# Rescheduling of the expert-mixing tail: step and top-k placement, gate-chunk loads moved from the sync engine to GpSimd, and a smaller wait before the one-hot tables are built

A Trainium2 kernel in raw Bass, reviewed for correctness before it was run.

## The reference

~~~python
import jax, jax.numpy as jnp
from jax import lax
import numpy as np
D_MODEL = 1024
BATCH = 1
SEQ = 128
DEPTH = 1
DEC_BATCH = 1
DEC_SEQ = 512
PAST_LEN = 128
GRID_W = 64
EPS = 1e-6
FOURIER_GROUPS = 8
FOURIER_GROUP_DIM = 128
FOURIER_DIM = FOURIER_GROUPS * FOURIER_GROUP_DIM
D_INNER = 2 * D_MODEL
HEAD_DIM = 64
N_HEADS = D_INNER // HEAD_DIM
N_GROUPS = 4
HEADS_PER_GROUP = N_HEADS // N_GROUPS
D_STATE = 128
GN = N_GROUPS * D_STATE
CONV_DIM = D_INNER + 2 * GN
CONV_W = 5
CHUNK = 128
COL_Z = FOURIER_DIM
COL_XBC = COL_Z + D_INNER
COL_DT = COL_XBC + CONV_DIM
COL_GATE = COL_DT + 2 * N_HEADS
D_IN_PROJ = COL_GATE + 2 * D_MODEL
PEER_HEADS = 8
N_KEYS = 128
N_EXPERTS = N_KEYS * N_KEYS
D_KEY = 256
HALF_KEY = D_KEY // 2
TOPK = 16
TOKEN_BLOCK = 128
kernel_name = 'hybrid_fnet_ssd_peer_diffusion_step'
def _rmsnorm(x, w):
    xf = x.astype(jnp.float32)
    y = xf * lax.rsqrt(jnp.mean(xf * xf, axis=-1, keepdims=True) + EPS)
    return (y * w.astype(jnp.float32)).astype(x.dtype)
def _grid_posemb(rows, dtype):
    r = jnp.repeat(jnp.arange(rows, dtype=jnp.float32), GRID_W)
    col = jnp.tile(jnp.arange(GRID_W, dtype=jnp.float32), rows)
    quarter = D_MODEL // 4
    omega = 1.0 / (10000.0 ** (jnp.arange(quarter, dtype=jnp.float32) / quarter))
    ar = r[:, None] * omega
    ac = col[:, None] * omega
    return jnp.concatenate([jnp.sin(ar), jnp.cos(ar), jnp.sin(ac), jnp.cos(ac)], axis=-1).astype(dtype)
def _fourier_mix(u):
    b, L, _ = u.shape
    ug = u.astype(jnp.float32).reshape(b, L, FOURIER_GROUPS, FOURIER_GROUP_DIM)
    f = jnp.fft.fft2(ug, axes=(1, 3), norm='ortho').real
    return f.reshape(b, L, FOURIER_DIM).astype(u.dtype)
def _centred_dwconv(u, w, bias):
    pad = CONV_W // 2
    L = u.shape[1]
    up = jnp.pad(u, ((0, 0), (pad, pad), (0, 0)))
    out = bias
    for k in range(CONV_W):
        out = out + up[:, k:k + L] * w[k]
    return out
def _ssd_scan(x, dt_raw, Bm, Cm, a_log, dt_bias, d_skip, h0):
    f32 = jnp.float32
    b, L = x.shape[:2]
    nc = L // CHUNK
    dt = jax.nn.softplus(dt_raw.astype(f32) + dt_bias.astype(f32))
    dA = dt * (-jnp.exp(a_log.astype(f32)))
    xf = x.astype(f32)
    xc = (xf * dt[..., None]).reshape(b, nc, CHUNK, N_GROUPS, HEADS_PER_GROUP, HEAD_DIM)
    dAc = dA.reshape(b, nc, CHUNK, N_GROUPS, HEADS_PER_GROUP)
    Bc = Bm.astype(f32).reshape(b, nc, CHUNK, N_GROUPS, D_STATE)
    Cc = Cm.astype(f32).reshape(b, nc, CHUNK, N_GROUPS, D_STATE)
    cs = jnp.cumsum(dAc, axis=2)
    lower = jnp.tril(jnp.ones((CHUNK, CHUNK), dtype=bool))[:, :, None, None]
    seg = cs[:, :, :, None] - cs[:, :, None, :]
    decay_in = jnp.exp(jnp.where(lower, seg, -jnp.inf))
    cb = jnp.einsum('bclgn,bcsgn->bclsg', Cc, Bc)
    y_diag = jnp.einsum('bclsg,bclsgr,bcsgrp->bclgrp', cb, decay_in, xc)
    decay_to_end = jnp.exp(cs[:, :, -1:] - cs)
    chunk_states = jnp.einsum('bctgn,bctgr,bctgrp->bcgrpn', Bc, decay_to_end, xc)
    chunk_decay = jnp.exp(cs[:, :, -1])
    def carry_state(h, inp):
        st, dec = inp
        return h * dec[..., None, None] + st, h
    h_init = h0.astype(f32).reshape(b, N_GROUPS, HEADS_PER_GROUP, HEAD_DIM, D_STATE)
    h_last, h_enter = lax.scan(carry_state, h_init,
                               (jnp.moveaxis(chunk_states, 1, 0), jnp.moveaxis(chunk_decay, 1, 0)))
    h_enter = jnp.moveaxis(h_enter, 0, 1)
    y_off = jnp.einsum('bctgn,bcgrpn,bctgr->bctgrp', Cc, h_enter, jnp.exp(cs))
    y = (y_diag + y_off).reshape(b, L, N_HEADS, HEAD_DIM) + d_skip.astype(f32)[:, None] * xf
    return y, h_last.reshape(b, N_HEADS, HEAD_DIM, D_STATE)
def _ssd_branch(u_z, u_xbc, u_dt, w_conv, b_conv, a_log, dt_bias, d_skip, w_norm, h0):
    b, L = u_xbc.shape[:2]
    xbc = jax.nn.silu(_centred_dwconv(u_xbc, w_conv, b_conv))
    x = xbc[..., :D_INNER].reshape(b, L, N_HEADS, HEAD_DIM)
    Bm = xbc[..., D_INNER:D_INNER + GN].reshape(b, L, N_GROUPS, D_STATE)
    Cm = xbc[..., D_INNER + GN:].reshape(b, L, N_GROUPS, D_STATE)
    rev = lambda t: jnp.flip(t, axis=1)
    y_f, h_f = _ssd_scan(x, u_dt[..., :N_HEADS], Bm, Cm, a_log[0], dt_bias[0], d_skip[0], h0[:, 0])
    y_b, h_b = _ssd_scan(rev(x), rev(u_dt[..., N_HEADS:]), rev(Bm), rev(Cm),
                         a_log[1], dt_bias[1], d_skip[1], h0[:, 1])
    y = (y_f + rev(y_b)).reshape(b, L, D_INNER)
    y = _rmsnorm(y * jax.nn.silu(u_z.astype(jnp.float32)), w_norm).astype(u_z.dtype)
    return y, jnp.stack([h_f, h_b], axis=1)
def _token_mixer(h, h0, w_in, w_conv, b_conv, a_log, dt_bias, d_skip, ssd_norm, w_fourier, w_ssd_out, w_out):
    b, L, _ = h.shape
    proj = h @ w_in
    a_out = _fourier_mix(proj[..., :FOURIER_DIM]) @ w_fourier
    s_y, h_fin = _ssd_branch(proj[..., COL_Z:COL_XBC], proj[..., COL_XBC:COL_DT], proj[..., COL_DT:COL_GATE],
                             w_conv, b_conv, a_log, dt_bias, d_skip, ssd_norm, h0)
    b_out = s_y @ w_ssd_out
    gates = jax.nn.sigmoid(proj[..., COL_GATE:].astype(jnp.float32)).reshape(b, L, 2, D_MODEL)
    merged = (gates[:, :, 0] * a_out.astype(jnp.float32) + gates[:, :, 1] * b_out.astype(jnp.float32)).astype(h.dtype)
    return merged @ w_out, h_fin
def _peer(h, w_query, sub_keys, expert_u, expert_v):
    shape = h.shape
    blocks = h.reshape(-1, TOKEN_BLOCK, D_MODEL)
    def block_fn(xb):
        t = xb.shape[0]
        q = (xb @ w_query).reshape(t, PEER_HEADS, 2, HALF_KEY)
        s = jnp.einsum('thik,hink->thin', q, sub_keys).astype(jnp.float32)
        v_half, i_half = lax.top_k(s, TOPK)
        cand = (v_half[:, :, 0, :, None] + v_half[:, :, 1, None, :]).reshape(t, PEER_HEADS, TOPK * TOPK)
        cand_idx = (i_half[:, :, 0, :, None] * N_KEYS + i_half[:, :, 1, None, :]).reshape(t, PEER_HEADS, TOPK * TOPK)
        top_v, top_pos = lax.top_k(cand, TOPK)
        idx = jnp.take_along_axis(cand_idx, top_pos, axis=-1)
        g = jax.nn.softmax(top_v, axis=-1)
        u = expert_u[idx]
        act = jax.nn.gelu(jnp.einsum('thkd,td->thk', u, xb).astype(jnp.float32))
        v = expert_v[idx]
        return jnp.einsum('thk,thkd->td', (g * act).astype(xb.dtype), v)
    return lax.map(block_fn, blocks).reshape(shape)
def _layer(x, cond, h0, lw):
    (w_ada, b_ada, n_mix_pre, n_mix_post, n_ffn_pre, n_ffn_post, w_in, w_conv, b_conv, a_log, dt_bias,
     d_skip, ssd_norm, w_fourier, w_ssd_out, w_out, peer_query, peer_sub_keys, peer_u, peer_v) = lw
    m = jax.nn.silu(cond.astype(jnp.float32)) @ w_ada.astype(jnp.float32) + b_ada.astype(jnp.float32)
    m = m.astype(x.dtype)[:, None, :]
    shift1, scale1, gate1, shift2, scale2, gate2 = jnp.split(m, 6, axis=-1)
    h = _rmsnorm(x, n_mix_pre) * (1 + scale1) + shift1
    mix, h_fin = _token_mixer(h, h0, w_in, w_conv, b_conv, a_log, dt_bias, d_skip, ssd_norm,
                              w_fourier, w_ssd_out, w_out)
    x = x + gate1 * _rmsnorm(mix, n_mix_post)
    h = _rmsnorm(x, n_ffn_pre) * (1 + scale2) + shift2
    x = x + gate2 * _rmsnorm(_peer(h, peer_query, peer_sub_keys, peer_u, peer_v), n_ffn_post)
    return x, h_fin
def setup_inputs(seed: int = 0) -> dict:
    key = jax.random.key(seed)
    ks = jax.random.split(key, 32)
    f32 = jnp.float32
    nrm = lambda k, shape, s: jax.random.normal(k, shape, f32) * s
    dt0 = jnp.exp(jax.random.uniform(ks[14], (DEPTH, 2, N_HEADS), f32, np.log(1e-3), np.log(1e-1)))
    return {
        'x_prompt': nrm(ks[0], (BATCH, SEQ, D_MODEL), 1.0),
        'x_sample': nrm(ks[1], (DEC_BATCH, DEC_SEQ, D_MODEL), 1.0),
        'state_ssd': nrm(ks[2], (DEC_BATCH, DEPTH, 2, N_HEADS, HEAD_DIM, D_STATE), 0.1),
        'c': nrm(ks[3], (DEC_BATCH, D_MODEL), 1.0),
        'c_ctx': nrm(ks[4], (D_MODEL,), 1.0),
        'w_ada': nrm(ks[5], (DEPTH, D_MODEL, 6 * D_MODEL), 0.3 * D_MODEL ** -0.5),
        'b_ada': nrm(ks[6], (DEPTH, 6 * D_MODEL), 0.02),
        'norm_mix_pre': 1.0 + nrm(ks[7], (DEPTH, D_MODEL), 0.02),
        'norm_mix_post': 1.0 + nrm(ks[8], (DEPTH, D_MODEL), 0.02),
        'norm_ffn_pre': 1.0 + nrm(ks[9], (DEPTH, D_MODEL), 0.02),
        'norm_ffn_post': 1.0 + nrm(ks[10], (DEPTH, D_MODEL), 0.02),
        'w_in': nrm(ks[11], (DEPTH, D_MODEL, D_IN_PROJ), D_MODEL ** -0.5),
        'w_conv': nrm(ks[12], (DEPTH, CONV_W, CONV_DIM), CONV_W ** -0.5),
        'b_conv': nrm(ks[13], (DEPTH, CONV_DIM), 0.02),
        'a_log': jnp.log(jax.random.uniform(ks[15], (DEPTH, 2, N_HEADS), f32, 1.0, 16.0)),
        'dt_bias': dt0 + jnp.log(-jnp.expm1(-dt0)),
        'd_skip': 1.0 + nrm(ks[16], (DEPTH, 2, N_HEADS), 0.1),
        'ssd_norm': 1.0 + nrm(ks[17], (DEPTH, D_INNER), 0.02),
        'w_fourier': nrm(ks[18], (DEPTH, FOURIER_DIM, D_MODEL), FOURIER_DIM ** -0.5),
        'w_ssd_out': nrm(ks[19], (DEPTH, D_INNER, D_MODEL), D_INNER ** -0.5),
        'w_out': nrm(ks[20], (DEPTH, D_MODEL, D_MODEL), D_MODEL ** -0.5),
        'peer_query': nrm(ks[21], (DEPTH, D_MODEL, PEER_HEADS * D_KEY), D_MODEL ** -0.5),
        'peer_sub_keys': nrm(ks[22], (DEPTH, PEER_HEADS, 2, N_KEYS, HALF_KEY), HALF_KEY ** -0.5),
        'peer_u': nrm(ks[23], (DEPTH, N_EXPERTS, D_MODEL), D_MODEL ** -0.5),
        'peer_v': nrm(ks[24], (DEPTH, N_EXPERTS, D_MODEL), D_MODEL ** -0.5),
    }
def reference(x_prompt, x_sample, state_ssd, c, c_ctx, w_ada, b_ada, norm_mix_pre, norm_mix_post,
              norm_ffn_pre, norm_ffn_post, w_in, w_conv, b_conv, a_log, dt_bias, d_skip, ssd_norm,
              w_fourier, w_ssd_out, w_out, peer_query, peer_sub_keys, peer_u, peer_v):
    rows = x_sample.shape[1] // GRID_W
    ctx = x_prompt
    lat = x_sample + _grid_posemb(rows, x_sample.dtype)[None]
    zero_state = jnp.zeros((x_prompt.shape[0], 2, N_HEADS, HEAD_DIM, D_STATE), jnp.float32)
    ctx_states = []
    for l in range(DEPTH):
        lw = (w_ada[l], b_ada[l], norm_mix_pre[l], norm_mix_post[l], norm_ffn_pre[l], norm_ffn_post[l],
              w_in[l], w_conv[l], b_conv[l], a_log[l], dt_bias[l], d_skip[l], ssd_norm[l],
              w_fourier[l], w_ssd_out[l], w_out[l], peer_query[l], peer_sub_keys[l], peer_u[l], peer_v[l])
        ctx, h_ctx = _layer(ctx, c_ctx[None, :], zero_state, lw)
        ctx_states.append(h_ctx.astype(x_prompt.dtype))
        lat, _ = _layer(lat, c, state_ssd[:, l], lw)
    y_prompt = ctx
    y_sample = lat
    new_state_ssd = jnp.stack(ctx_states, axis=1)
    return (y_prompt, y_sample, new_state_ssd)
_drawn_inputs = setup_inputs
def setup_inputs(seed=0):
    import zlib
    import numpy as np
    out = dict(_drawn_inputs(seed))
    spreads = {}
    factors = {'state_ssd': 3.555,
     'norm_mix_post': 4.766,
     'norm_ffn_post': 8.0,
     'd_skip': 2.868,
     'ssd_norm': 4.597}
    for name, (base, spread) in spreads.items():
        noise = np.random.default_rng([zlib.crc32(name.encode()), seed]).standard_normal(out[name].shape)
        drawn = base * np.exp(spread * noise) if base else spread * noise
        out[name] = __import__('jax').numpy.asarray(drawn.astype(out[name].dtype))
    for name, factor in factors.items():
        out[name] = (out[name] * factor).astype(out[name].dtype)
    return out
~~~

## The kernel before

This version passed the check below.

Parts that the change does not touch are left out, as marked.

~~~python
from contextlib import ExitStack, contextmanager
import numpy as np
import concourse.bass as bass
from concourse import mybir
from concourse.bass import ds
F32 = mybir.dt.float32
BF16 = mybir.dt.bfloat16
U32 = mybir.dt.uint32
I32 = mybir.dt.int32
ACT = mybir.ActivationFunctionType
ALU = mybir.AluOpType
AX = mybir.AxisListType
P = 128
D = 1024
KT = D // P
NT = 5
LAT = (NT - 1) * P
TOK = NT * P
HEADS, HD, NG = 32, 64, 4
HG = HEADS // NG
GC = HG * HD
DI = HEADS * HD
TAPS = 5
COL_Z, COL_X = 1024, 3072
COL_B, COL_C = COL_X + DI, COL_X + DI + NG * P
COL_DT = COL_X + DI + 2 * NG * P
COL_GATE = COL_DT + 2 * HEADS
D_IN = COL_GATE + 2 * D
PH, TOPK, NKEY = 8, 16, 128
EPS = 1e-6
GELU_C, GELU_A = float(np.sqrt(2 / np.pi)), 0.044715
NEG = -1e30
LOWEST = -3.0e38
NS = NT * PH
SH1, SC1, GA1, SH2, SC2, GA2 = range(6)
JOB_ADA, JOB_XBC, JOB_U, JOB_TAIL = 0, 12, 20, 22
CTX, LAT4 = (0,), (1, 2, 3, 4)
STAGES = ("GB0", "SO0", "SO1", "GB1", "SO2", "SO3", "WO0", "WO1")
TAIL = ([("c", n) for n in ("Z0", "Z1", "Z2", "Z3", "FO0", "FO1", "GA0", "GA1") + STAGES]
# ... lines 40 to 42 left out
TILES = {"c": CTX, "l": LAT4}
JOB = {job: JOB_TAIL + i for i, job in enumerate(TAIL)}
# ... lines 45 to 51 left out
Q = product_numbers()
# ... lines 53 to 61 left out
G = gate_numbers()
def g_end(who, name):
    return G[who, name] + len(TILES[who])
SQ_Y = {(0, j): j + 1 for j in range(4)}
SQ_Y.update({(t, j): 8 + 4 * j + t - 1 for j in range(4) for t in LAT4})
SQ_M = {(0, 0): 5, (0, 1): 6}
SQ_X = {0: 7}
WO_ORDER = (3, 4, 1, 2)
for n_, t_ in enumerate(WO_ORDER):
    SQ_M[t_, 0], SQ_M[t_, 1], SQ_X[t_] = 24 + 3 * n_, 25 + 3 * n_, 26 + 3 * n_
ROOT_Y = {"c": 1, "l": 4}
ROOT_M, ROOT_N = {0: 2}, {0: 3}
# ... lines 74 to 80 left out
XB_UNITS = 7
EVEN = LAT // 2 + 1
LEAD = 20
CSTEPS = PH * TOPK + LEAD
WITH = {"FO1": (1, 1, 1, 1), "GA0": (1, 1, 1, 1), "GA1": (1, 1, 1, 1), "Z0": (2, 2, 2, 2), "Z1": (2, 2, 2, 2),
        "Z2": (2, 2, 2, 2), "Z3": (2, 2, 2, 2), "GB0": (3, 3, 3, 3), "SO0": (2, 2, 2, 2), "SO1": (2, 2, 2, 2),
        "GB1": (3, 3, 3, 3), "SO2": (2, 2, 2, 2), "SO3": (2, 2, 2, 2), "WO0": (2, 2, 2, 2), "WO1": (2, 2, 2, 2)}
TOPS_AT = {2: 2, 8: 3, 14: 4, 20: 5, 26: 6, 32: 7}
# ... lines 89 to 98 left out
GATES, GATES_DONE, STEPS_DONE = gates_before()
PICKS = PH * TOPK
APART, WHOLE = (1, 2), (3, 4)
GATHERED = 3 * PICKS
APART_LEAD = 40
V_ROWS, U_ROWS, LATE_ROWS = (0, 1, 2, 3), (4, 5, 6, 7), (6, 7, 8, 9)
def row_slot(kind, k):
    j = k - PICKS
    if kind == "u":
        if j < 0:
            return U_ROWS[k % 4]
        return (U_ROWS + V_ROWS)[j % 8] if j < 32 else LATE_ROWS[j % 4]
    late = k - (GATHERED - APART_LEAD)
    return V_ROWS[k % 4] if late < 0 else (V_ROWS + LATE_ROWS)[late % 8]
ROW_ORDER = ([row for j in range(PICKS + LEAD) for row in [("u", j)] * (j < PICKS) + [("v", j - LEAD)] * (j >= LEAD)]
             + [row for j in range(2 * PICKS + APART_LEAD)
                for row in [("u", PICKS + j)] * (j < 2 * PICKS) + [("v", PICKS + j - APART_LEAD)] * (j >= APART_LEAD)])
def turns(slots):
    seen, number, before = {}, [], []
    for k, slot in enumerate(slots):
        before.append(seen.get(slot, (0, None))[1])
        seen[slot] = (seen.get(slot, (0, None))[0] + 1, k)
        number.append(seen[slot][0])
    return number, before
ROW_TURN, ROW_BEFORE = turns([row_slot(kind, k) for kind, k in ROW_ORDER])
ROW_NUMBER = {row: n for n, row in enumerate(ROW_ORDER)}
ASTEPS = 2 * PICKS + APART_LEAD
CTX_BESIDE = (5, 5, 5, 5, 4, 4, 0, 0)
APART_BESIDE = (0, 0, 0, 0, 0, 8, 8, 8)
APART_TOP_BESIDE = {3: 0, 5: 1, 7: 2}
APART_TOP_AT = {16 * n - 9: n for n in range(3, 2 * PH)}
APART_EARLY = 34
SOFTMAX_AT = 8
UNITS = 64
UNIT = 4
HOTS = 4
APART_BUILD = [int(u % 6 == 1) for u in range(UNITS)]
APART_BETWEEN = 104
HALF = NKEY // 2
FIRST_ORDER = list(range(0, 32)) + list(range(56, 64)) + list(range(32, 56))
SECOND_ORDER = list(range(HALF))
NSLOT = 6
BLOCKS = ([("u", i) for i in FIRST_ORDER]
          + [blk for i in SECOND_ORDER for blk in (("v", i), ("u", HALF + i))]
          + [("v", HALF + i) for i in SECOND_ORDER])
B_SLOT = ([n % NSLOT for n in range(HALF)] + [n % NSLOT for n in range(2 * HALF)] + [n % NSLOT for n in range(HALF)])
B_TURN, B_BEFORE = turns(B_SLOT)
B_NUMBER = {blk: n for n, blk in enumerate(BLOCKS)}
U_ORDER = FIRST_ORDER + [HALF + i for i in SECOND_ORDER]
S_NUMBER = {i: n for n, i in enumerate(U_ORDER)}
def after_step(n):
    return 16 * n + 24
START_1 = sum(APART_BESIDE) + APART_EARLY
START_BETWEEN = START_1 + sum(APART_BUILD)
START_LAST = START_BETWEEN + APART_BETWEEN
def gates_of_apart():
    at = {}
    for n in range(2 * PH):
        step = after_step(n)
        if step < START_1:
            where = ("first", 54 + 4 * n)
        elif step < START_BETWEEN:
            where = ("build", (step - START_1) * UNITS // sum(APART_BUILD))
        elif step < START_LAST:
            where = ("between", (step - START_BETWEEN) * HALF // APART_BETWEEN)
        else:
            where = ("last",)
        at.setdefault(where, []).append(PH + n)
    return at
APART_GATES = gates_of_apart()
GROUPS, IN_GROUP = 8, 2 * P // 8
CHUNK = 4
MULT_LAG = 20
def mults_at():
    at = {}
    for n in range(HALF):
        at.setdefault(START_BETWEEN + (MULT_LAG + n) * APART_BETWEEN // HALF, []).append(n)
    return at
MULTS_AT = mults_at()
GATE_BANKS = (6, 7, 0, 1, 2, 3)
NORM_STEP = max(PICKS + APART_LEAD, START_LAST)
NORM_TOPS = PH + min(n for j, n in APART_TOP_AT.items() if j > NORM_STEP)
RESULT_1_AT = NORM_STEP + 8
BESIDE = {2: 3, 5: 4, 8: 5}
THIRDS = (0, 3, 6, KT)
COPY_AT = {u + 1: i for u, i in BESIDE.items()}
CONV_AT = {2: 2, 4: 3, 7: 4}
SILU_AT = {1: 0, 2: 1, 3: 2, 5: 3, 8: 4}
FOURIER_BESIDE = {0: 3, 1: 4, 2: 5, 3: 6, 4: 7, 6: 8, 8: 9}
TURN = (4, 3, 2, 1, 0)
STATES = [(1, 4), (1, 3), (1, 2), (1, 0), (0, 0), (0, 1), (0, 2), (0, 3)]
def loaded(n):
    slot, turn = n % 2, n // 2
    extra = 0
    if slot == 1 and n >= JOB_XBC:
        extra = min((n - JOB_XBC) // 2 + 1, NG)
    return 16 * (turn + 1 + extra)
# ... lines 196 to 213 left out
def layer_kernel(nc, a, outs):
    y_out, st_out = outs
    with ExitStack() as ctx:
        def sb(name, shape, dt=F32):
            return ctx.enter_context(nc.sbuf_tensor(name, shape, dt))
        def sem(name):
            return ctx.enter_context(nc.semaphore(name))
        bank = [ctx.enter_context(nc.psum_tensor(f"bank{i}", [P, 512], F32)) for i in range(8)]
# ... lines 222 to 241 left out
        KB = 256
        arena = sb("arena", [P, 200 * KB])
        def at(kb, n):
            o = int(kb * KB)
            assert o + n <= 200 * KB, (kb, n)
            return arena[:, o:o + n]
# ... lines 248 to 253 left out
        Y = Yf.rearrange("p (j t c) -> p j t c", j=4, t=NT)
# ... lines 255 to 260 left out
        BT, CT = at(114.5, TOK), at(117, TOK)
# ... lines 262 to 266 left out
        H = at(165.75, 8 * 512).rearrange("p (d s c) -> p d s c", d=2, s=4)
# ... lines 268 to 275 left out
        FT = at(158, KT * TOK).rearrange("p (k t) -> p k t", k=KT)
# ... lines 277 to 331 left out
        staged = [at(20 + 8 * i, HALF * IN_GROUP).rearrange("p (i t) -> p i t", i=HALF) for i in range(2)]
        gates_in = [at(131.25 + 4 * i, GROUPS * CHUNK * IN_GROUP).rearrange("p (g i t) -> p g i t", g=GROUPS, i=CHUNK)
                    for i in range(2)]
        blocks = [at(20 + 4 * i, D) for i in range(NSLOT)]
        Aw = at(44, HALF * 2 * P).rearrange("p (i t) -> p i t", i=HALF)
        def entries(which, n, count=1):
# ... lines 338 to 340 left out
        IDX, DTAB, WTAB = range(3)
# ... lines 342 to 356 left out
        S = {}
        def s(name):
            if name not in S:
                S[name] = sem(name)
            return S[name]
        NAMES = ("consts_in x_in pos_in w_free tm_full tm_free tr_full tr_free cond_ready ada_rows ada_done coef_ready "
# ... lines 363 to 368 left out
                 "vc_used pv_done out_ready out_done ew_done gw_done tw_full tw_out ieq_done ihot_done jhot_done "
                 "g_full g_done gs_staged gm_done s_full s_out av_done dve act waited")
        for nm in NAMES.split():
            s(nm)
        w_in = [sem("w_slot0_in"), sem("w_slot1_in")]
        row_in = [sem(f"row_slot{i}_in") for i in range(10)]
        staged_out = [sem(f"staged_slot{i}_out") for i in range(2)]
        gates_sem = [sem(f"gates_slot{i}_in") for i in range(2)]
        b_in = [sem(f"block_slot{i}_in") for i in range(NSLOT)]
        gates_far = nc.dram_tensor("gates_far", (GROUPS, P, HALF * IN_GROUP), F32).ap()
        block = ctx.enter_context(nc.Block())
        win = a["w_in"].rearrange("(k p) n -> p k n", p=P)
        CONSTS = ["shp", "sel", "cond", "ada_b", "norms", "ssd_norm", "conv_w", "conv_b", "a_log", "dt_bias", "d_skip"]
        def wait_alone(eng, semaphore, value):
            eng.wait_ge(semaphore, value)
            if not isinstance(value, int):
                eng.sem_inc(s("waited"), 1)
        @block.sync
        def _(sp):
# ... lines 388 to 394 left out
            def load(n, src, cols, first=False, k=KT, off=0):
                if not first:
                    wait_alone(sp, s("w_free"), n - 1)
                dst = ring[n % 2 if isinstance(n, int) else load.slot]
                dst = dst.rearrange("p (k c) -> p k c", k=k)[:, :, off:off + cols]
                sp.dma_start(dst, src).then_inc(w_in[n % 2 if isinstance(n, int) else load.slot], 16)
            wada = a["w_ada"].rearrange("(k p) n -> p k n", p=P)
            load(0, wada[:, :, 0:512], 512, True)
# ... lines 403 to 436 left out
            def slot_free(n):
# ... lines 438 to 440 left out
                who, name = TAIL[n - 2 - JOB_TAIL]
                if name[0] == "Q" and who == "c":
                    sp.wait_ge(s("ch_full"), 6 * NG + int(name[1]) + 1)
                elif name[0] == "Q":
                    sp.wait_ge(s("fq_full"), 8 * int(name[1]) + 8)
                elif who == "l" and name[:2] == "WO":
                    sp.wait_ge(s("tm_full"), q_end("l", "WO1"))
                else:
                    sp.wait_ge(s("tm_full"), q_end(who, name))
            def load_tail(who, name):
                n, j = JOB[who, name], int(name[-1])
                slot_free(n)
                wide = slice(512 * j, 512 * j + 512)
# ... lines 454 to 482 left out
            load_tail("l", "WO1")
            sp.wait_ge(s("tr_full"), T_ML + 8)
            sp.dma_start(pos1, a["pos"].rearrange("(t p) c -> p t c", p=P)).then_inc(s("pos1_in"), 16)
            load_tail("l", "Q0")
            load_tail("l", "Q1")
            sp.wait_ge(s("tm_full"), q_end("l", "WO1"))
            sp.dma_start(keys_l, a["keys"]).then_inc(s("keys_l_in"), 16)
            load_tail("l", "Q2")
            load_tail("l", "Q3")
            def block_free(n):
                before = B_BEFORE[n]
                if before is None:
                    last = {JOB["l", f"Q{j}"] % 2: j for j in range(4)}
                    sp.wait_ge(s("fq_full"), 8 * last[0 if n < 4 else 1] + 8)
                    return
                kind, i = BLOCKS[before]
                if kind == "u":
                    sp.wait_ge(s("s_full"), S_NUMBER[i] + 1)
                else:
                    sp.wait_ge(s("av_done"), i + 1)
            def load_block(n):
                kind, i = BLOCKS[n]
                block_free(n)
                if HALF <= n < HALF + NSLOT and B_SLOT[n] >= 4:
                    sp.wait_ge(s("g_full"), UNITS)
                src = a["peer_ut"][i] if kind == "u" else a["peer_v"][NKEY * i:NKEY * i + NKEY, :]
                sp.dma_start(blocks[B_SLOT[n]], src).then_inc(b_in[B_SLOT[n]], 16)
            far = gates_far.rearrange("g p (i t) -> p g i t", i=HALF)
            def load_gates(c):
                if c >= 2:
                    sp.wait_ge(s("gm_done"), CHUNK * (c - 1))
                sp.dma_start(gates_in[c % 2], far[:, :, CHUNK * c:CHUNK * c + CHUNK, :]).then_inc(gates_sem[c % 2], 16)
            for n in range(HALF):
                load_block(n)
            for q in range(GROUPS):
                sp.wait_ge(s("gs_staged"), (IN_GROUP // UNIT) * (q + 1))
                sp.dma_start(gates_far[q], staged[q % 2].rearrange("p i t -> p (i t)")).then_inc(staged_out[q % 2], 16)
            for q in range(2):
                sp.wait_ge(staged_out[q], 8 * GROUPS)
            chunks = iter(range(HALF // CHUNK))
            for n in range(HALF, len(BLOCKS)):
                load_block(n)
                passed = (n - HALF) // 2 if n < 3 * HALF else HALF + (n - 3 * HALF) // 2
                if n == HALF + NSLOT:
                    load_gates(next(chunks))
                    load_gates(next(chunks))
                if n % 2 and passed >= MULT_LAG + 7 and (passed - MULT_LAG - 7) % CHUNK == 0:
                    c = next(chunks, None)
                    if c is not None:
                        load_gates(c)
            for c in chunks:
                load_gates(c)
            sp.wait_ge(s("out_done"), 16 * NT)
            sp.wait_ge(s("cst_out"), NG * 32 + 16)
        @block.tensor
        def _(pe):
            for nm in ("y_full",):
                pe.nop().then_inc(s(nm), 1)
            mm = nc.tensor.matmul
            def need(n):
                pe.wait_ge(w_in[n % 2], loaded(n))
            pe.wait_ge(s("cond_ready"), 1)
            pe.wait_ge(s("consts_in"), 16 * len(CONSTS))
            def ada_rows(n, slot, first=False):
                pe.wait_ge(w_in[slot], (n - slot) * 8 + 16)
                if not first:
                    pe.wait_ge(s("ada_rows"), n - 1)
                w = ring[slot].rearrange("p (k c) -> p k c", k=KT)
                for k in range(KT):
                    last = mm(bank[slot][0:2, :], cond[:, k, :], w[:, k, :], start=(k == 0), stop=(k == KT - 1))
                last.then_inc(s("w_free"), 1)
            ada_rows(0, 0, True)
            ada_rows(1, 1, True)
            with pe.Fori(1, 6) as i:
                ada_rows(i * 2, 0)
                ada_rows(i * 2 + 1, 1)
            for m in range(48):
                if m % 4 == 0:
                    pe.wait_ge(s("ada_rows"), m // 4 + 1)
                last = nc.tensor.transpose(bank[7][:, 2 * m:2 * m + 2], adar[0:2, m * P:(m + 1) * P], ident[0:2, 0:2])
            last.then_inc(s("ada_done"), 1)
            def transpose_unit(u, blocks, bk=None):
                if not isinstance(u, int) or u >= 2:
                    pe.wait_ge(s("tr_free"), u - 1)
                b = bank[5 + (u % 2 if bk is None else bk)]
                for i, blk in enumerate(blocks):
                    last = nc.tensor.transpose(b[:, i * P:(i + 1) * P], blk, ident)
# ... lines 570 to 575 left out
            def xbc_tile(g, i, thirds=(0, 1, 2)):
# ... lines 577 to 579 left out
                if i == 4:
                    pe.wait_ge(w_in[1], g * 32 + loaded(JOB_XBC + 1))
                if thirds[0] == 0 and (i or not isinstance(g, int)):
                    pe.wait_ge(s("ch_free"), g * 6 + i)
                w = ring[i // 4].rearrange("p (k c) -> p k c", k=KT)
# ... lines 585 to 628 left out
            def scan_group(g, overlap):
# ... lines 630 to 671 left out
                for u in range(2 * NT):
                    c, hq = divmod(u, 2)
                    if u + 1 < 2 * NT:
                        decay_rows(u + 1)
                    if overlap and u < 9:
                        xbc_tile(g + 1, 3 + u // 3, (u % 3,))
                    if not overlap and u in FOURIER_BESIDE:
                        beside(FOURIER_BESIDE[u])
                    if c and not hq:
                        pe.wait_ge(s("cb_done"), g + 1)
                        pe.wait_ge(s("y_free"), g * NT + c + 1)
# ... lines 683 to 686 left out
                    pe.wait_ge(s("m_done"), g * 10 + u + 1)
                    if c >= 2 and not hq:
                        pe.wait_ge(s("y_free"), g * NT + c)
                    for j in range(4):
# ... lines 691 to 861 left out
            def queries(half, pair):
                n = query_unit(half, pair)
                if half % 4 == 0 and pair == 0:
                    need(JOB["l", f"Q{half // 4}"])
                if n >= 4:
# ... lines 867 to 899 left out
            def s_block(i):
                n, number = S_NUMBER[i], B_NUMBER["u", i]
                pe.wait_ge(b_in[B_SLOT[number]], 16 * B_TURN[number])
                if n >= 2:
                    pe.wait_ge(s("s_out"), n - 1)
                ut = blocks[B_SLOT[number]].rearrange("p (k j) -> p k j", k=KT)
                for k in range(KT):
                    last = mm(bank[4 + n % 2][:, 0:2 * P], ut[:, k, :], h2Tp[1][:, k, :], start=(k == 0), stop=(k == KT - 1))
                last.then_inc(s("s_full"), 1)
            def turn_tables():
                pe.wait_ge(s("gw_done"), 1)
# ... lines 911 to 924 left out
            def v_block(i):
                number = B_NUMBER["v", i]
                pe.wait_ge(b_in[B_SLOT[number]], 16 * B_TURN[number])
                if i >= HALF:
                    pe.wait_ge(s("gm_done"), i - HALF + 1)
                v = blocks[B_SLOT[number]]
                for t in range(2):
# ... lines 932 to 941 left out
            for u in range(UNITS):
                build_unit(u)
            pe.wait_ge(s("g_done"), UNITS)
            pe.wait_ge(s("gs_staged"), UNITS)
            for i in SECOND_ORDER:
                v_block(i)
# ... lines 948 to 951 left out
        def _(act):
            A = nc.scalar.activation
# ... lines 954 to 1005 left out
            def scan_exps(g, overlap):
# ... lines 1007 to 1019 left out
                for e in range(20):
# ... lines 1021 to 1034 left out
                    if not overlap and e == 1:
                        take_fourier(1)
                    if not overlap and d and u == 0:
                        take_fourier(2)
                    if not overlap and d and u - 1 in FOURIER_BESIDE:
                        take_fourier(FOURIER_BESIDE[u - 1])
            for i in range(6):
# ... lines 1042 to 1052 left out
            def square(n, src, col, dst=None):
                if n >= 3:
                    act.wait_ge(s("sq_done"), n - 2)
                A(dump[n % 2] if dst is None else dst, src, ACT.Square, accum_out=stat[:, col:col + 1]).then_inc(s("sq_done"), 1)
            def root(cols, n):
                act.wait_ge(s("var"), n)
# ... lines 1059 to 1074 left out
            def take_wo(who, name, t, i):
                j = int(name[-1])
                q = out_product(t, j) if t else Q[who, name]
                act.wait_ge(s("tm_full"), q + 1)
# ... lines 1079 to 1259 left out
            def take_s(n, i):
                act.wait_ge(s("s_full"), n + 1)
                if i >= HALF:
                    act.wait_ge(s("av_done"), i - HALF + 1)
# ... lines 1264 to 1285 left out
            def take_gates(u):
                first = UNIT * u % IN_GROUP
                if not first and u * UNIT >= 2 * IN_GROUP:
                    act.wait_ge(staged_out[u * UNIT // IN_GROUP % 2], 16 * (u * UNIT // IN_GROUP // 2))
                act.wait_ge(s("g_done"), u + 1)
                A(staged[u * UNIT // IN_GROUP % 2][:, :, first:first + UNIT],
# ... lines 1292 to 1299 left out
            for u in range(HOTS):
                weigh_i(u)
            for u in range(UNITS):
                take_gates(u)
                if u + HOTS < UNITS:
                    weigh_i(u + HOTS)
                for item in APART_GATES.get(("build", u), []):
# ... lines 1307 to 1336 left out
            store(2, 5)
        @block.gpsimd
        def _(pool):
            TT = nc.gpsimd.tensor_tensor
            with pool.Fori(0, NG) as g:
                x8 = [xtok[:, c, :].rearrange("p (r w) -> p r w", r=HG) for c in range(NT)]
                pool.wait_ge(s("tabs_ready"), 1)
                wait_alone(pool, s("y_full"), g * 10 + 1)
                for k, (d, c) in enumerate(STATES):
                    if k < 4:
                        wait_alone(pool, s("tr_free"), g * XB_UNITS + T_XB + TURN.index(c) + 1)
                    TT(xd[:, k, :].rearrange("p (r w) -> p r w", r=HG), x8[c],
                       dtd[:, c, ds(g * HG + 32 * d, HG)].unsqueeze(2).broadcast_to([P, HG, HD]),
                       ALU.mult).then_inc(s("xd_ready"), 1)
                def decay_dt(u):
                    c, hq = divmod(u, 2)
                    wait_alone(pool, s("e_done"), g * 20 + 2 * u + 2)
                    eb = Ee[:, 2 * (u % 2) + 1]
                    TT(eb, eb, dt_[:, c, ds(g * HG + 32 + 4 * hq, 4)].unsqueeze(2).broadcast_to([P, 4, P]),
                       ALU.mult).then_inc(s("eb_ready"), 1)
                def x_skip(c):
                    wait_alone(pool, s("y_free"), g * NT + c + 1)
                    TT(xD.rearrange("p (r w) -> p r w", r=HG), x8[c],
                       dsum[:, ds(g * HG, HG)].unsqueeze(2).broadcast_to([P, HG, HD]),
# ... lines 1361 to 1365 left out
            def row_free(kind, k):
                before = ROW_BEFORE[ROW_NUMBER[kind, k]]
                if before is not None:
                    kind_before, k_before = ROW_ORDER[before]
                    pool.wait_ge(s("u_used" if kind_before == "u" else "vc_used"), k_before + 1)
            def u_row(k):
                row_free("u", k)
                slot = row_slot("u", k)
                nc.gpsimd.indirect_dma_start(
                    rowbuf[slot], None, a["peer_u"],
                    bass.IndirectOffsetOnAxis(ap=entries(IDX, k), axis=0)).then_inc(row_in[slot], 16)
            def v_row(k):
                row_free("v", k)
                slot = row_slot("v", k)
                nc.gpsimd.indirect_dma_start(
                    rowbuf[slot], None, a["peer_v"],
                    bass.IndirectOffsetOnAxis(ap=entries(IDX, k), axis=0)).then_inc(row_in[slot], 16)
            pool.wait_ge(s("sc_free"), 4)
            for j in range(CSTEPS):
                if j < PICKS:
                    if j % TOPK == 0:
                        pool.wait_ge(s("topk_done"), j // TOPK + 1)
                    u_row(j)
                if j == LEAD - 1:
                    pool.wait_ge(s("tm_full"), q_end("l", "FO1"))
                if j >= LEAD:
                    v_row(j - LEAD)
            asteps = iter(range(ASTEPS))
            def rows_of_apart(n):
                for _ in range(n):
                    j = next(asteps, None)
                    if j is None:
                        return
                    if j < 2 * PICKS:
                        if j % TOPK == 0:
                            pool.wait_ge(s("topk_done"), PH + j // TOPK + 1)
                        if j == 32:
                            pool.wait_ge(s("out_done"), 16)
                        u_row(PICKS + j)
                    if j >= APART_LEAD:
                        v_row(PICKS + j - APART_LEAD)
            rows_of_apart(START_1)
            def gate_block(n):
                pool.wait_ge(s("s_out"), HALF + n + 1)
                pool.wait_ge(gates_sem[n // CHUNK % 2], 16 * (n // CHUNK // 2 + 1))
                part = Aw[:, n, :].rearrange("p (g t) -> p g t", g=GROUPS)
                TT(part, part, gates_in[n // CHUNK % 2][:, :, n % CHUNK, :], ALU.mult).then_inc(s("gm_done"), 1)
            rows_of_apart(START_BETWEEN - START_1)
            for j in range(START_BETWEEN, ASTEPS):
                rows_of_apart(1)
                for n in MULTS_AT.get(j, []):
                    gate_block(n)
        @block.vector
        def _(dve):
            for nm in ("y_free",):
                dve.nop().then_inc(s(nm), 1)
            V = nc.vector
            TT, TS, STT, CP = V.tensor_tensor, V.tensor_scalar, V.scalar_tensor_tensor, V.tensor_copy
            ch = Chain(dve, s("dve"))
            def rstd(cols, n, std_sem, var_sem, turn=1):
                TS(cols, cols, 1.0 / n, EPS, ALU.mult, ALU.add).then_inc(s(var_sem), 1)
                dve.wait_ge(s(std_sem), turn)
            dve.wait_ge(s("consts_in"), 16 * len(CONSTS))
            CP(identb[:], ident)
            CP(selb[:], sel[:])
            CP(iota16[:], shp[:, 6, 0:TOPK])
            V.memset(eps[:], EPS)
            CP(maskb[:], shp[:, 4:6, :]).then_inc(s("identb_ready"), 1)
            TT(dsum[:], hrow[:, 2, 0:HEADS], hrow[:, 2, HEADS:], ALU.add)
            dve.wait_ge(s("x_in"), 16 * NT)
            dve.wait_ge(s("pos_in"), 64)
            for t in range(1, NT):
                TT(x0[:, t, :], x0[:, t, :], pos0[:, t - 1, :], ALU.add).then_inc(s("x_ready"), 1)
            dve.wait_ge(s("ssq1"), NT)
            rstd(stat[:, 0:NT], D, "std1", "var1")
            ch(V.reciprocal(stat[:, 0:NT], stat[:, 0:NT]))
            dve.wait_ge(s("x_ready"), NT - 1)
            for t in range(NT):
                TS(x0[:, t, :], x0[:, t, :], stat[:, t:t + 1], None, ALU.mult).then_inc(s("xn_ready"), 1)
            dve.wait_ge(s("ada_done"), 1)
# ... lines 1446 to 1472 left out
            STT(tmp, v, -1.0, v, ALU.mult, ALU.min).then_inc(s("v_ready"), 1)
            TS(dt_, v, 0.0, None, ALU.max)
            ch(TS(hrow[:, 0, :], hrow[:, 0, :], -1.0, None, ALU.mult))
            dve.wait_ge(s("softp"), 1)
# ... lines 1477 to 1508 left out
            def scan_group(g, overlap):
# ... lines 1510 to 1524 left out
                for k, (d, c) in enumerate(STATES):
# ... lines 1526 to 1532 left out
                    else:
                        dve.wait_ge(s("st_full"), g * 8 + k + 1)
                        CP(cst[:, d, :], bank[k % 2][:, :]).then_inc(s("st_free"), 1)
                    if k == 2 and overlap:
                        convolve(g + 1, 1)
                def chunk_out(c):
# ... lines 1539 to 1551 left out
                for u in range(2 * NT):
# ... lines 1553 to 1560 left out
                    TT(Mm[:, u % 2], ef, cbT[:, c, :].unsqueeze(1).broadcast_to([P, 4, P]),
                       ALU.mult).then_inc(s("m_done"), 1)
                    if not hq:
                        if c:
                            chunk_out(c - 1)
                    if overlap and u in CONV_AT:
                        convolve(g + 1, CONV_AT[u])
                chunk_out(NT - 1)
# ... lines 1569 to 1590 left out
            def merge(who, name):
                j = int(name[-1])
                for i, t in enumerate(TILES[who]):
                    n = G[who, name] + i
# ... lines 1595 to 1604 left out
            def rstd_y(first, end, turn):
                dve.wait_ge(s("sq_done"), max(SQ_Y[t, 3] for t in range(first, end)))
                cols = stat[:, 30 + first:30 + end]
                ch(V.tensor_reduce(cols, stat[:, 10 + 4 * first:10 + 4 * end].rearrange("p (t j) -> p t j", j=4), AX.X, ALU.add))
# ... lines 1609 to 1624 left out
            def best16(vals, idx, src, src2):
                ch(V.max(vals[:, 0:8], src))
                V.max_index(idx[:, 0:8], vals[:, 0:8], src)
                ch(V.match_replace(src2, vals[:, 0:8], src, LOWEST))
                ch(V.max(vals[:, 8:16], src2))
                ch(V.max_index(idx[:, 8:16], vals[:, 8:16], src2))
            def top(item):
# ... lines 1632 to 1646 left out
                best16(tv, tp, cand, cand2)
                over = entries(DTAB, item * TOPK, TOPK) if t not in WHOLE else d_w[:, t - 3, TOPK * h:TOPK * h + TOPK]
                TS(over, tv, tv[:, 0:1], None, ALU.subtract)
                TS(tij[:, 0:16], tp, 4, None, ALU.logical_shift_right)
# ... lines 1651 to 1690 left out
            def context_step(j):
                if j < PH * TOPK:
                    u_dot(j)
                if LEAD - 1 <= j < CSTEPS - 1 and j % TOPK == LEAD - 1 - TOPK:
                    weights(j // TOPK - 1)
                    dve.wait_ge(s("w_done"), j // TOPK)
                if j >= LEAD:
                    v_add(j - LEAD)
                if j in TOPS_AT:
                    top(TOPS_AT[j])
            steps = iter(range(CSTEPS))
            def context_steps(n):
                for _ in range(n):
                    j = next(steps, None)
                    if j is not None:
                        context_step(j)
            def beside(who, name, i):
# ... lines 1708 to 1761 left out
            for n, t in enumerate(WO_ORDER):
# ... lines 1763 to 1765 left out
                make_h2(t, mix(t), h2a[:, t - 1, :] if t in APART else mix(t))
            asteps = iter(range(ASTEPS))
            def apart_steps(n):
                for _ in range(n):
                    j = next(asteps, None)
                    if j is None:
                        return
                    if j < 2 * PICKS:
                        u_dot(PICKS + j)
                    if j >= APART_LEAD:
                        if j % TOPK == APART_LEAD % TOPK:
                            weights(PH + (j - APART_LEAD) // TOPK)
                        v_add(PICKS + j - APART_LEAD)
                    if j in APART_TOP_AT:
                        if APART_TOP_AT[j] == NORM_TOPS - PH:
                            dve.wait_ge(s("pv_done"), 2)
                        top(PH + APART_TOP_AT[j])
                    if j == ASTEPS - 8:
                        results_whole()
                    if j == RESULT_1_AT:
                        result(1, pv_a[0], row(3, 1), 2, 1)
            def result(t, pv, gain, done, n):
                dve.wait_ge(s("pv_done"), done)
                ch(V.reciprocal(pstat[:, n, 2:3], pstat[:, n, 1:2]))
                ch(STT(pv, pv, pstat[:, n, 2:3], gain, ALU.mult, ALU.mult))
                TT(x1(t), pv, x1(t), ALU.add).then_inc(s("out_ready"), 1)
            def results_whole():
                for t in WHOLE:
                    dve.wait_ge(s("pv_done"), 2 + t)
                    ch(V.reciprocal(pstat[:, t, 2:3], pstat[:, t, 3:4]))
                    for half in range(2):
                        part = slice(512 * half, 512 * half + 512)
                        ch(STT(pv_a[0][:, part], bank[2 * (t - 3) + half][:, :], pstat[:, t, 2:3], row(3, 1)[:, part],
                               ALU.mult, ALU.mult))
                    TT(x1(t), pv_a[0], x1(t), ALU.add).then_inc(s("out_ready"), 1)
            def weigh_whole():
                dve.wait_ge(s("ew_done"), 1)
                by_head = d_w.rearrange("p t (h k) -> p (t h) k", h=PH)
                ch(V.tensor_reduce(sums_w, by_head, AX.X, ALU.add))
                ch(V.reciprocal(sums_w, sums_w))
                TT(by_head, by_head, sums_w.unsqueeze(2).broadcast_to([P, 2 * PH, TOPK]), ALU.mult).then_inc(s("gw_done"), 1)
            def equal(u):
                if u >= HOTS:
                    dve.wait_ge(s("g_full"), u - HOTS + 1)
                for w, hot, done in ((0, hot_i, "ieq_done"), (1, hot_j, "jhot_done")):
                    if w and u < HOTS:
                        dve.wait_ge(s("s_full"), HALF)
                    TT(hot[u % HOTS], iota.unsqueeze(1).broadcast_to([P, UNIT, P]),
                       turned_w[:, w, UNIT * u:UNIT * u + UNIT].unsqueeze(2).broadcast_to([P, UNIT, P]),
                       ALU.is_equal).then_inc(s(done), 1)
            def gate_unit(u):
                dve.wait_ge(s("g_full"), u + 1)
                if u == 0:
                    dve.wait_ge(s("s_out"), HALF)
                part = Aw[:, :, UNIT * u:UNIT * u + UNIT]
                TT(part, part, bank[GATE_BANKS[u % 6]][:, :].rearrange("p (t i) -> p i t", t=UNIT)[:, 0:HALF, :],
                   ALU.mult).then_inc(s("g_done"), 1)
            def build():
                for u in range(HOTS):
                    equal(u)
                for u in range(UNITS):
                    apart_steps(APART_BUILD[u])
                    gate_unit(u)
                    if u + HOTS < UNITS:
                        equal(u + HOTS)
            context_steps(4)
            for h in range(PH):
                top(3 * PH + h)
                top(4 * PH + h)
                context_steps(CTX_BESIDE[h])
                if h in APART_TOP_BESIDE:
                    top(PH + APART_TOP_BESIDE[h])
                if h == 6:
                    result(0, pv_c, row(3, 0), 1, 0)
                apart_steps(APART_BESIDE[h])
            apart_steps(SOFTMAX_AT)
            weigh_whole()
            apart_steps(APART_EARLY - SOFTMAX_AT)
            dve.wait_ge(s("tw_out"), 1)
            build()
# ... lines 1846 to 1892 left out
def kernel(**inputs):
# ... lines 1894 to 1897 left out
    args = {k: nc.dram_tensor(f"in_{k}", v.shape, mybir.dt.from_np(v.dtype), kind="ExternalInput").ap()
            for k, v in arrays.items()}
    outs = (nc.dram_tensor("y_out", (TOK, D), F32, kind="ExternalOutput").ap(),
            nc.dram_tensor("state_out", (2, P, DI), F32, kind="ExternalOutput").ap())
# ... lines 1902 to 1907 left out
~~~

## The change

The change rebalances the last phase. More per-token row steps (15 instead of 11) run inside the 64-unit gate build, and fewer run ahead of it. Each top-k of the apart tiles in `APART_TOP_AT` moves five steps earlier, so the row gathers have their indices in time. The reload of gate chunks from `gates_far` moves to the GpSimd queue, next to the multiplies that consume them, so in its second block loop the sync engine only streams expert blocks. The Vector engine also starts the second one-hot table as soon as the block slots under it are free, without waiting for the whole first half.

~~~diff
--- before.py
+++ after.py
@@ -125,15 +125,15 @@
 ASTEPS = 2 * PICKS + APART_LEAD
 CTX_BESIDE = (5, 5, 5, 5, 4, 4, 0, 0)
 APART_BESIDE = (0, 0, 0, 0, 0, 8, 8, 8)
 APART_TOP_BESIDE = {3: 0, 5: 1, 7: 2}
-APART_TOP_AT = {16 * n - 9: n for n in range(3, 2 * PH)}
-APART_EARLY = 34
+APART_TOP_AT = {16 * n - 14: n for n in range(3, 2 * PH)}
+APART_EARLY = 27
 SOFTMAX_AT = 8
 UNITS = 64
 UNIT = 4
 HOTS = 4
-APART_BUILD = [int(u % 6 == 1) for u in range(UNITS)]
+APART_BUILD = [int(u % 4 == 2 and u < 60) for u in range(UNITS)]
 APART_BETWEEN = 104
 HALF = NKEY // 2
 FIRST_ORDER = list(range(0, 32)) + list(range(56, 64)) + list(range(32, 56))
 SECOND_ORDER = list(range(HALF))
@@ -506,33 +506,17 @@
                 if HALF <= n < HALF + NSLOT and B_SLOT[n] >= 4:
                     sp.wait_ge(s("g_full"), UNITS)
                 src = a["peer_ut"][i] if kind == "u" else a["peer_v"][NKEY * i:NKEY * i + NKEY, :]
                 sp.dma_start(blocks[B_SLOT[n]], src).then_inc(b_in[B_SLOT[n]], 16)
-            far = gates_far.rearrange("g p (i t) -> p g i t", i=HALF)
-            def load_gates(c):
-                if c >= 2:
-                    sp.wait_ge(s("gm_done"), CHUNK * (c - 1))
-                sp.dma_start(gates_in[c % 2], far[:, :, CHUNK * c:CHUNK * c + CHUNK, :]).then_inc(gates_sem[c % 2], 16)
             for n in range(HALF):
                 load_block(n)
             for q in range(GROUPS):
                 sp.wait_ge(s("gs_staged"), (IN_GROUP // UNIT) * (q + 1))
                 sp.dma_start(gates_far[q], staged[q % 2].rearrange("p i t -> p (i t)")).then_inc(staged_out[q % 2], 16)
             for q in range(2):
                 sp.wait_ge(staged_out[q], 8 * GROUPS)
-            chunks = iter(range(HALF // CHUNK))
             for n in range(HALF, len(BLOCKS)):
                 load_block(n)
-                passed = (n - HALF) // 2 if n < 3 * HALF else HALF + (n - 3 * HALF) // 2
-                if n == HALF + NSLOT:
-                    load_gates(next(chunks))
-                    load_gates(next(chunks))
-                if n % 2 and passed >= MULT_LAG + 7 and (passed - MULT_LAG - 7) % CHUNK == 0:
-                    c = next(chunks, None)
-                    if c is not None:
-                        load_gates(c)
-            for c in chunks:
-                load_gates(c)
             sp.wait_ge(s("out_done"), 16 * NT)
             sp.wait_ge(s("cst_out"), NG * 32 + 16)
         @block.tensor
         def _(pe):
@@ -1404,18 +1388,30 @@
                         u_row(PICKS + j)
                     if j >= APART_LEAD:
                         v_row(PICKS + j - APART_LEAD)
             rows_of_apart(START_1)
+            far = gates_far.rearrange("g p (i t) -> p g i t", i=HALF)
+            def load_gates(c):
+                if c >= 2:
+                    pool.wait_ge(s("gm_done"), CHUNK * (c - 1))
+                nc.gpsimd.dma_start(gates_in[c % 2], far[:, :, CHUNK * c:CHUNK * c + CHUNK, :]).then_inc(gates_sem[c % 2], 16)
             def gate_block(n):
                 pool.wait_ge(s("s_out"), HALF + n + 1)
                 pool.wait_ge(gates_sem[n // CHUNK % 2], 16 * (n // CHUNK // 2 + 1))
                 part = Aw[:, n, :].rearrange("p (g t) -> p g t", g=GROUPS)
                 TT(part, part, gates_in[n // CHUNK % 2][:, :, n % CHUNK, :], ALU.mult).then_inc(s("gm_done"), 1)
             rows_of_apart(START_BETWEEN - START_1)
             for j in range(START_BETWEEN, ASTEPS):
                 rows_of_apart(1)
+                if j == START_BETWEEN + 12:
+                    for q in range(2):
+                        pool.wait_ge(staged_out[q], 8 * GROUPS)
+                    load_gates(0)
+                    load_gates(1)
                 for n in MULTS_AT.get(j, []):
                     gate_block(n)
+                    if n % CHUNK == CHUNK - 1 and n // CHUNK + 2 < HALF // CHUNK:
+                        load_gates(n // CHUNK + 2)
         @block.vector
         def _(dve):
             for nm in ("y_free",):
                 dve.nop().then_inc(s(nm), 1)
@@ -1808,9 +1804,9 @@
                 if u >= HOTS:
                     dve.wait_ge(s("g_full"), u - HOTS + 1)
                 for w, hot, done in ((0, hot_i, "ieq_done"), (1, hot_j, "jhot_done")):
                     if w and u < HOTS:
-                        dve.wait_ge(s("s_full"), HALF)
+                        dve.wait_ge(s("s_full"), max(n + 1 for n in range(HALF) if B_SLOT[n] >= 4))
                     TT(hot[u % HOTS], iota.unsqueeze(1).broadcast_to([P, UNIT, P]),
                        turned_w[:, w, UNIT * u:UNIT * u + UNIT].unsqueeze(2).broadcast_to([P, UNIT, P]),
                        ALU.is_equal).then_inc(s(done), 1)
             def gate_unit(u):
~~~

## The check

The check is the build for the chip, then a run in the instruction-level simulator with its race detector on. The run must end, and the outputs must be finite and agree with the reference within bounds. The ways it can end:

A. it passes
B. a data race: two accesses to the same memory (SBUF, PSUM or DRAM) that nothing orders, a PSUM bank conflict among them
C. a semaphore race: a wait that different increments can meet, or an increment or clear that is not ordered with a wait and can change what the wait sees
D. deadlock or hang: instructions wait on each other for ever, whether the build finds the cycle, the simulator stops, or the run times out
E. NaN or inf turns up in an output or on the way
F. wrong values: finite, but they differ from the reference by more than the check allows
G. a read of memory that was never written or still holds another tile's data, or an access out of bounds
H. the build refuses the kernel: no space, an operand or instruction that the hardware rules do not allow, or a check of the builder such as low-precision accumulation
I. the chip stops the program with an error

## The review, before the run

**New numbers.** `sum(APART_BESIDE)` is 24, so `START_1` = 51. `APART_BUILD` is true for u = 2, 6, …, 58, which is 15 steps, so `START_BETWEEN` = 66 and `START_LAST` = 170. `NORM_STEP` = max(168, 170) = 170. `NORM_TOPS` stays 20, and `RESULT_1_AT` = 178.

**`gates_in` first load.**
- Its address (131.25 KB) is probably shared with build-time tables.
- The old load sat behind `g_full`, `staged_out` and `av_done` on the sync engine. The new one waits only for `pool.wait_ge(staged_out[q], 8 * GROUPS)`.
- Each slot gets four DMAs of 16, so 64 is the final count.
- Group 7's DMA follows `gs_staged` 64, which follows `take_gates(63)`, then `g_done` 64, then `g_full` 64. All build readers on PE, ACT and DVE are therefore ordered before the load.
- The same wait orders the DRAM writes of `gates_far` before the reads.

**`gates_in` reuse.**
- After `gate_block(n)` with n % 4 == 3, chunk c = n//4 + 2 waits for `gm_done` ≥ 4(c−1) = n+1, which is the last reader of that slot.
- Chunks 0 and 1 are loaded at step 78. Chunks 2 to 15 follow, the last issued after n = 55.
- Each `gates_sem` gets eight increments of 16. The wait `16 * (n // CHUNK // 2 + 1)` matches, and two loads of one slot are never in flight together.
- The first multiply is at step 66 + 32 = 98, after the load at 78; the last is at 200, below `ASTEPS` = 296.

**Pool stall at step 78.** Dve's build ends after step 65, and its rows are issued before pool stops. Staging needs ACT, SP and the build, none of which needs a row after 65. No cycle.

**Multiplies against rows.** `gate_block(n)` needs ACT's second-half block n, and the multiply lags by 20 blocks. ACT's gate for item 4 sits at block 13 and needs dot step 79. Pool passes 79 long before it blocks at 98. Later items keep the same margin.

**`s_full` wait.** For n < 64, `B_SLOT[n]` = n % 6, so the last uses of slots 4 and 5 are n = 58 and 59, and the wait becomes 60. Staging fills 20–36 KB during the build and SP holds slots ≥ 4 behind `g_full`. `hot_j` therefore appears to be 36–44 KB, exactly slots 4 and 5. No load before n = 68 touches them. `staged` over slots 0–3 is written by ACT, which waits for `s_full` itself in `take_s`. `gate_unit(0)` still waits for `g_full` and `s_out` 64.

**Tops.** They now fall at 34, 50, 66, …, 226. None falls in build steps 51–65. Pool needs item 4 at step 64, and it is ready at 50. Item n is needed at 16n and is ready at 16n−14.

**Step 178.** `top(20)` with its `pv_done` ≥ 2 wait and `result(1, …)` now share one step, the top first. Tile 1's last `v_add` is at 167, and item 11's top is at 162. ACT's gate before the norm, item 10, needs step 175. No cycle, and `pv_a[0]` is not touched again until 288.

**Gates.** Item 2 moves from ("first", 62) to ("build", 21). It needs dots through step 47, done before step 51, and its weights are read at 72. Weights of item 1 at step 56 (u = 22) need the gate at ("first", 58), which ACT does before its build loop.

**Other checks.** Row slots, turns and `ROW_ORDER` do not depend on the moved constants. The gate DMA keeps its shape and dtype (fp32 on both sides), and the arithmetic is unchanged.

**Least trusted place.** The hidden body of `entries`. If the apart tables were a ring of four items, top n at 16n−14 would overwrite item n−4 before its last `v_add` at 16n−9. A full table is much more likely. The ("build", …) gate branch was unused before and comes second.

Chances: A 86%, B 5%, C 1%, D 3%, E 0.5%, F 3%, G 0.5%, H 0.8%, I 0.2%.

Forecast: A

## The result

The version passed the check. It also gave the right result on a Trainium2 chip.

## An earlier try

An earlier version of this change failed with a data race:

~~~text
RaceCondition: Single-core race (core 0)
READ(gates_far) without proper synchronization with prior op WRITE(gates_far) that updates staged_slot1_out to 64, but this READ only waited on staged_slot1_out >= 48. Both are SDMA packets (numbered per (queue, engine) ring, over the whole run, in the order their producers registered them): prior is packets on HWDGE queue of SP (qSPDynamicHW) engines 0,1,2,3,4,5,6,7,8,9,10,11,12,13,14,15 (#181 on engine 0); current is packets on SWDGE queue 0 (qPoolDynamic) engines 0,1,2,3,4,5,6,7,8,9,10,11,12,13,14,15 (#374 on engine 0): different DMA queues, and nothing but a waited semaphore orders packets [cut]
Prior Instruction I-442 :  SP DMACopy wait:S[gs_staged]>=64 out=[dt.float32@gates_far_set+1835008:[[2048, 128], [1, 2048]]] in=[dt.float32@arena_set+7168:[[51200, 128], [1, 2048]]] queue=qSPDynamicHW mode=Copy oob_is_err=True cce_op=AluOpType.bypass single_packet=False ant_dge_precooked=True  update:S[staged_slot1_out]+=16
[cut]
~~~

From that version to this one:

~~~diff
--- before.py
+++ after.py
@@ -1399,19 +1399,20 @@
                 pool.wait_ge(gates_sem[n // CHUNK % 2], 16 * (n // CHUNK // 2 + 1))
                 part = Aw[:, n, :].rearrange("p (g t) -> p g t", g=GROUPS)
                 TT(part, part, gates_in[n // CHUNK % 2][:, :, n % CHUNK, :], ALU.mult).then_inc(s("gm_done"), 1)
             rows_of_apart(START_BETWEEN - START_1)
             for j in range(START_BETWEEN, ASTEPS):
                 rows_of_apart(1)
                 if j == START_BETWEEN + 12:
                     for q in range(2):
                         pool.wait_ge(staged_out[q], 8 * GROUPS)
-                        load_gates(q)
+                    load_gates(0)
+                    load_gates(1)
                 for n in MULTS_AT.get(j, []):
                     gate_block(n)
                     if n % CHUNK == CHUNK - 1 and n // CHUNK + 2 < HALF // CHUNK:
                         load_gates(n // CHUNK + 2)
         @block.vector
         def _(dve):
             for nm in ("y_free",):
                 dve.nop().then_inc(s(nm), 1)
             V = nc.vector
~~~

## Which parts matter

Each of these was run through the same check:

- the change without its part at lines 510 to 514 (from `far = gates_far.rearrange("g p (i t) -> p g i t", i=HALF)`) of the kernel before: passed the check
- the change without its part at lines 1416 to 1812 (from `for n in MULTS_AT.get(j, []):`) of the kernel before: deadlocked ("DeadlockException: Deadlock detected! / simulate(): machine quiescent with 47 timeline(s) still parked — deadlock: /   core 0 I-10841: parked on SemWait { wait: SyncWait { sync_type: semaphore, id: 219, ant_name: Some("gates_slot0_in"), wait_mode: sem_ge_imm, wait_value: Some(16), wait_reg: None }, receive_overhead_ns: 35 }")

## Why

**The DRAM hand-off `gates_far` is where the earlier try raced.** SP writes one group at a time: `gates_far[q]` from `staged[q % 2]`, with the increment on `staged_out[q % 2]`. Even groups therefore count on semaphore 0 and odd groups on semaphore 1, four DMAs of 16 each, final value 64.

Pool reads across groups: `far[:, :, CHUNK * c:CHUNK * c + CHUNK, :]` takes four rows of all eight. Every chunk thus depends on writes that count on both semaphores. In this version both waits of `pool.wait_ge(staged_out[q], 8 * GROUPS)` stand ahead of `load_gates(0)` and `load_gates(1)`, so each load follows all eight writes.

The earlier try called `load_gates(q)` inside the same `for q in range(2)` loop. Chunk 0 was then issued after the wait on semaphore 0 alone. The message names the unordered write at offset 1835008, which is 7 × 128 × 2048, group 7. That write is due to bring `staged_slot1_out` to 64. The 48 that the read was known to have counts only groups 1, 3 and 5. The Trainium skill, page "DMA: Bandwidth & Descriptors", says that a dependent DMA must wait on the first DMA's completion semaphore. Matching the loop index to the slot index was the slip: q numbers a staging slot on one line and a chunk on the next.

**The loads must exist, and must come before the multiplies.** SP no longer calls `load_gates`. On Pool, chunks 0 and 1 are issued at step 66 + 12 = 78, and `MULTS_AT` places the first `gate_block` at 66 + 32 = 98.

The run without the part from line 1416 on had no call left on either engine. Pool parked on `gates_slot0_in` at 16, which is the wait of `gate_block(0)`. The holder would have been the earlier `load_gates(0)` of the same queue. That increment no longer existed, so the deadlock was certain.

**Reuse of `gates_in`.** After `gate_block(n)` with n % 4 = 3, chunk n // 4 + 2 goes into the slot just read. `pool.wait_ge(s("gm_done"), CHUNK * (c - 1))` asks for n + 1, the multiply just issued. Each `gates_sem` receives eight loads, 128 in all, and the last wait, for n = 60 to 63, asks for 16 × 8 = 128. Dropping the `gm_done` wait would leave the reload unordered with that multiply (not run).

**The smaller `s_full` wait.** Blocks 0 to 63 use slot n % 6, and the last in slots 4 and 5 are 58 and 59, so the bound is 60. SP holds the next loads into those slots, n = 68 and 69, behind `g_full` at `UNITS`. A bound of 59 would not cover block 59 in slot 5 (not run). That `hot_j` lies on these slots is inferred; its address is not printed.

**The moved schedule.** Fifteen build steps give `START_BETWEEN` = 66. Item 2's gate moves to the build at unit 21 and needs dots through step 47, all done before the build starts at 51.

**What the evidence does not settle.** The run without the deletion at 510 to 514 only kept an unused definition, so its pass says little. The other partial run also restored the old `s_full` wait, but the missing loads hide any effect of that. The top-k placement and the build counts were not run apart from the rest. Speed is not shown.

## On a chip

The version also gave the right result on a Trainium2 chip, so correctness there is shown for that run. Timing is open: the gate loads are now issued from GpSimd, and by the Trainium skill's page "SBUF — State Buffer" such a DMA can be held up in descriptor generation while the Vector engine runs a 2-port perf mode. Nothing shown measures whether that happens here.

## The review in hindsight

The forecast was right. What decided it was counting the moved loads: 64 as the final value of `staged_out`, loads at step 78 ahead of the first multiply at 98, the `gm_done` wait equal to n + 1, and eight increments of 16 per `gates_sem`. The deadlocked partial run, which lacked the calls at step 78, the reloads and the new `s_full` wait together, stopped at the first wait that `load_gates(0)` serves, so that call is needed.

One step is right for this version but argued too loosely. "The same wait orders the DRAM writes of `gates_far` before the reads" treats two waits as one. Each chunk reads all eight groups, so each load needs all eight writes complete, and here the placement of the loads after the loop provides that. The sentence would have read the same for the earlier try, which raced. The slice `far[:, :, ...]` set beside `staged_out[q % 2]` shows the need. The place it trusted least, `entries`, was not where the earlier try broke.

## What to carry to other kernels

When a buffer is written in pieces that count on several semaphores, and a later DMA reads across all the pieces, check that the waits prove every piece's write complete before the first such read, not just before the last. In a loop that waits for slot q and then issues load q, check that load q reads nothing written from a slot not yet waited for. When loads move to another engine's queue, check that every consumer's wait still has a producer, issued before it if both stand in one queue; otherwise the wait never ends.
